# One transformer layer: two attention groups, squared-ReLU feed-forward, RMS norms

A Trainium2 kernel in Tile, and a series of changes to it. Each change is traced through the code, then its result is given.

The kernel projects Q, K and V from the normed input, runs two kinds of windowed attention, applies the output projection, and ends with a squared-ReLU feed-forward and a final RMS norm. Operands are split into a high and a low F32R part, and each projection and feed-forward product takes three matmuls in `mm3`. Attention is cut into units: `first` issues score matmuls and exponentials, `second` issues transposes (`turn`) and value matmuls (`apply`), and `interleave` mixes one unit's `second` with a later unit's `first` and with projection steps from `fill`. Every TensorE instruction goes through `pe`, which chains it behind the one before it, so TensorE runs in the order of the code. Other ordering comes from tile dependencies, from the edges that `load` adds behind marked loads, and from limited slots, above all those of the tags `pg`, `P`, `PT`, `S` and `w`.

## The inputs

The reference program's inputs, by name, type and shape:

~~~text
x: float32 [1, 1024, 1024]
norm1_g: float32 [1, 1024]
w_in: float32 [1, 1024, 2304]
sinks_a: float32 [1, 8]
rel_bias_b: float32 [1, 8, 257]
out_norm_a_g: float32 [1, 512]
out_norm_b_g: float32 [1, 512]
w_out: float32 [1, 1024, 1024]
norm2_g: float32 [1, 1024]
w_ff1: float32 [1, 1024, 4096]
w_ff2: float32 [1, 4096, 1024]
final_norm_g: float32 [1024]
~~~

## The kernel

This version passes the check below.

~~~python
from contextlib import ExitStack
import concourse.bass as bass
import concourse.tile as tile
from concourse import mybir
from concourse._compat import with_exitstack
from concourse.masks import make_identity
F32 = mybir.dt.float32
F32R = mybir.dt.float32r
AF = mybir.ActivationFunctionType
ALU = mybir.AluOpType
PSUM = bass.MemoryType.PSUM
DRAM = bass.MemoryType.DRAM
P = 128
SEQ = 1024
D = 1024
NK = D // P
TB = SEQ // P
HALF = 512
DFF = 4096
NF = DFF // P
HD = 64
EPS = 1e-6
NEG = -1e30
BIG = 3e38
QA0, KA0, VA0, QB0, KB0, VB0 = 0, 512, 640, 768, 1280, 1792
NPAGES = 35
FG = 2
LOOK_AHEAD = 2
START_FILL = 3
A_FILL = 7
B_FILL = (11, 14)
LAST_FILL = ((9, 9), (13, 12))
POOL_NORM = ((1, 0), (1, 1))
@with_exitstack
def kernel_body(
    ctx: ExitStack,
    tc: tile.TileContext,
    x: bass.AP,
    xT: bass.AP,
    norm1_g: bass.AP,
    w_in: bass.AP,
    sinks: bass.AP,
    relb: bass.AP,
    dist: bass.AP,
    og: bass.AP,
    w_out: bass.AP,
    norm2_g: bass.AP,
    w_ff1: bass.AP,
    w_ff2: bass.AP,
    final_g: bass.AP,
    out: bass.AP,
):
    nc = tc.nc
    cp = ctx.enter_context(tc.tile_pool(name="cp", bufs=1))
    main = ctx.enter_context(tc.tile_pool(name="main", bufs=1))
    small = ctx.enter_context(tc.tile_pool(name="small", bufs=4))
    dp = ctx.enter_context(tc.tile_pool(name="dp", bufs=1, space=DRAM))
    def f(ap):
        return ap.bitcast(F32)
    def page(shape, name, dt=F32R):
        return main.tile(shape, dt, tag="pg", bufs=NPAGES, name=name)
    def stage(shape, name):
        return main.tile(shape, F32, tag="ws", bufs=3, name=name)
    ident = cp.tile([P, P], F32, name="ident")
    make_identity(nc, ident)
    ones = cp.tile([P, 1], F32, name="ones")
    nc.vector.memset(ones, 1.0)
    eps4 = cp.tile([P, 1], F32, name="eps4")
    nc.vector.memset(eps4, EPS / 4)
    nsink = cp.tile([P, 8], F32, name="nsink")
    psink = cp.tile([P, 8], F32, name="psink")
    ogc = cp.tile([P, 8], F32, name="ogc")
    g1c = cp.tile([P, 8], F32, name="g1c")
    nc.scalar.dma_start(g1c, norm1_g)
    warm = cp.tile([P, 1], F32, name="warm")
    nc.scalar.activation(warm, eps4, AF.Sqrt)
    last_load = [None]
    def load(dst, src, mark=False):
        ins = nc.sync.dma_start(dst, src)
        if last_load[0] is not None:
            dep = mybir.DependencyInfo(mybir.DependencyClass.NoSync, mybir.DependencyReason.DATA)
            tc.add_manual_dep(ins.ins, last_load[0], dep, reason="program order")
        if mark:
            last_load[0] = ins.ins.name
    pe_order = {"on": False, "last": None}
    def pe(ins):
        if pe_order["on"]:
            if pe_order["last"] is not None:
                dep = mybir.DependencyInfo(mybir.DependencyClass.NoSync, mybir.DependencyReason.DATA)
                tc.add_manual_dep(ins.ins, pe_order["last"], dep, reason="program order")
            pe_order["last"] = ins.ins.name
    def matmul(*args, **kw):
        pe(nc.tensor.matmul(*args, **kw))
    def transpose(*args):
        pe(nc.tensor.transpose(*args))
    def split_l(engine, lo, full, hi):
        engine.tensor_tensor(lo, full, f(hi), ALU.subtract)
    def rstd(ss, n, width, name, r=None):
        if r is None:
            r = small.tile([P, width], F32, tag=f"rs{width}", name=f"r_{name}")
        u = small.tile([P, width], F32, tag=f"ru{width}", name=f"u_{name}")
        w = small.tile([P, width], F32, tag=f"rw{width}", name=f"w_{name}")
        q = small.tile([P, width], F32, tag=f"rq{width}", name=f"q_{name}")
        nc.scalar.activation(u, ss, AF.Sqrt, bias=eps4, scale=1.0 / (4 * n))
        nc.vector.tensor_scalar(w, ss, 1.0 / (4 * n), EPS / 4, ALU.mult, ALU.add)
        nc.vector.reciprocal(q, u)
        nc.vector.tensor_tensor(w, w, q, ALU.mult)
        nc.vector.tensor_tensor(w, w, u, ALU.add)
        nc.vector.reciprocal(r, w)
        return r
    def mm3(ps, a, b, start, stop):
        matmul(ps, a[0], b[0], start=start, stop=False)
        matmul(ps, a[0], b[1], start=False, stop=False)
        matmul(ps, a[1], b[0], start=False, stop=stop)
    def load_weight(src, shape, name, low_engine, cuts=1, pieces=1):
        st = stage(shape, f"st_{name}")
        w = [page(shape, f"w{hl}_{name}") for hl in range(2)]
        def steps():
            n = shape[1] // cuts
            for i in range(0, shape[1], n):
                load(st[:, i : i + n], src[:, i : i + n])
                for j in range(i, i + n, n // pieces):
                    c = slice(j, j + n // pieces)
                    nc.scalar.activation(w[0][:, c], st[:, c], AF.Copy)
                    split_l(low_engine, w[1][:, c], st[:, c], w[0][:, c])
                yield
        if cuts > 1:
            return w, steps()
        for _ in steps():
            pass
        return w
    yd = dp.tile([8, P, SEQ], F32, name="yd")
    ap_ = ExitStack()
    sp_ = ExitStack()
    sp = sp_.enter_context(tc.tile_pool(name="sp", bufs=1))
    sps = sp_.enter_context(tc.tile_pool(name="sps", bufs=1, space=PSUM))
    r1 = cp.tile([P, TB], F32, name="r1")
    R1 = page([P, SEQ], "R1", F32)
    xT_src = xT.rearrange("(k p) s -> p k s", p=P)
    nT = [[[page([P, 2, HALF], f"nT{t}{hl}{g}") for g in range(4)] for hl in range(2)] for t in range(2)]
    xs = {}
    def load_xT(t, k):
        if k % 2 == 0:
            xs[t] = sp.tile([P, 2, HALF], F32, tag="xs", bufs=6, name=f"xs{t}{k // 2}")
        src = xs[t][:, k % 2]
        nc.sync.dma_start(src, xT_src[:, k, t * HALF : (t + 1) * HALF])
        gain = g1c[:, k : k + 1]
        hi, lo = (nT[t][hl][k // 2][:, k % 2] for hl in range(2))
        nc.scalar.activation(hi, src, AF.Copy, scale=gain)
        nc.vector.scalar_tensor_tensor(lo, src, gain, f(hi), ALU.mult, ALU.subtract)
    def token_scales(t):
        ss = small.tile([P, 4], F32, tag="ss4", name=f"ss1_{t}")
        for b in range(4):
            tb = 4 * t + b
            xr = sp.tile([P, D], F32, tag="xr", bufs=4, name=f"xr{tb}")
            load(xr, x[tb * P : (tb + 1) * P, :], True)
            nc.scalar.activation(xr, xr, AF.Square, accum_out=ss[:, b : b + 1])
        rstd(ss, D, 4, f"n1_{t}", r1[:, 4 * t : 4 * t + 4])
    def scales_along(t):
        tp = sps.tile([P, HALF], F32, tag="r", bufs=2, name=f"r1_{t}")
        for b in range(4):
            transpose(tp[:, b * P : (b + 1) * P], r1[:, 4 * t + b : 4 * t + b + 1].to_broadcast([P, P]), ident)
        nc.scalar.activation(R1[:, t * HALF : (t + 1) * HALF], tp, AF.Copy)
    def project(acc, w, t, ks=range(NK)):
        for k in ks:
            n = [nT[t][hl][k // 2][:, k % 2, :] for hl in range(2)]
            mm3(acc, (w[0][:, k], w[1][:, k]), n, k == 0, k == NK - 1)
    def place(acc, kind, name, dst, t, low_engine):
        if name == "vA":
            st = page([P, 2, HALF], f"ts_{name}_{t}")
        else:
            st = main.tile([P, 2, HALF], F32R, tag="tst", bufs=2, name=f"ts_{name}_{t}")
        c = slice(t * HALF, (t + 1) * HALF)
        if kind == "v":
            nc.vector.tensor_tensor(f(st[:, 0]), acc, R1[:, c], ALU.mult)
            return lambda *where: turn_v(st, name, dst, t, *where)
        if kind[0] == "q":
            nc.vector.scalar_tensor_tensor(f(st[:, 1]), acc, HD**-0.5, R1[:, c], ALU.mult, ALU.mult)
        else:
            nc.vector.tensor_tensor(f(st[:, 1]), acc, R1[:, c], ALU.mult)
        nc.scalar.activation(st[:, 0], f(st[:, 1]), AF.Copy)
        if kind[0] == "q":
            split_l(low_engine, st[:, 1], f(st[:, 1]), st[:, 0])
            for s in range(2):
                flip = s if kind == "q" else int(kind[1])
                for hl in range(2):
                    half = hl ^ flip
                    nc.sync.dma_start(f(dst[s][half * HD : (half + 1) * HD, c]), f(st[s * HD : (s + 1) * HD, hl]))
        else:
            split_l(low_engine, dst[2][:, c], f(st[:, 1]), st[:, 0])
            for s in range(2):
                for rep in range(2):
                    nc.sync.dma_start(f(dst[s][rep * HD : (rep + 1) * HD, c]), f(st[s * HD : (s + 1) * HD, 0]))
    def turn_v(st, name, dst, t, psum, tag, bufs):
        tp = psum.tile([P, 4, 2, HD], F32, tag=tag, bufs=bufs, name=f"vt_{name}_{t}")
        for b in range(4):
            transpose(tp[:, b].rearrange("p a c -> p (a c)"), f(st[:, 0, b * P : (b + 1) * P]), ident)
        hi = dst[t][:, :, :, :HD]
        nc.scalar.activation(hi, tp, AF.Copy)
        split_l(nc.vector, dst[t][:, :, :, HD:], tp, hi)
    def proj_weight(c0, name, low_engine, *cuts):
        return load_weight(w_in[:, c0 : c0 + P].rearrange("(k p) c -> p k c", p=P), [P, NK, P], name, low_engine, *cuts)
    def new_q(name):
        return [page([P, SEQ], f"Q{name}{s}") for s in range(2)]
    def new_k(name):
        return [page([P, SEQ], f"K{name}{s}") for s in range(3)]
    def new_v(name):
        return [page([P, 4, 2, 2 * HD], f"V{name}{t}") for t in range(2)]
    def in_proj(c0, kind, name, dst, new):
        w = proj_weight(c0, name, nc.gpsimd)
        yield
        later = None
        for t in range(2):
            acc = aps.tile([P, HALF], F32, tag="w", bufs=3, name=f"ip_{name}_{t}")
            for k in range(NK):
                project(acc, w, t, (k,))
                if k == 2 and later:
                    later(aps, "w", 3)
                if k == NK - 1:
                    if t == 0:
                        dst.extend(new(name))
                    later = place(acc, kind, name, dst, t, nc.gpsimd)
                yield
        if later:
            yield
            yield
            later(aps, "w", 3)
    dve, pool = nc.vector, nc.gpsimd
    KA, VA, Q = new_k("A"), new_v("A"), new_q("A0")
    first = [("k", KA0, "kA", KA), ("q0", QA0, "qA0", Q), ("v", VA0, "vA", VA)]
    def load_steps(plan):
        for work in plan:
            if isinstance(work, int):
                load_xT(0, work)
            else:
                next(work)
    pe_order["on"] = True
    wk, k_steps = proj_weight(KA0, "kA", dve, 4)
    wq, q_steps = proj_weight(QA0, "qA0", pool, 2)
    load_steps([0, k_steps, 1, k_steps, 2, 3, k_steps, q_steps, 4, 5, k_steps, 6, q_steps, 7])
    wts = [wk, wq, proj_weight(VA0, "vA", pool)]
    token_scales(0)
    for k in range(NK):
        load_xT(1, k)
    token_scales(1)
    def first_acc(n, t):
        return sps.tile([P, HALF], F32, tag="ip", bufs=6, name=f"ip_{first[n][2]}_{t}")
    def first_place(n, t, acc):
        kind, _, name, dst = first[n]
        return place(acc, kind, name, dst, t, nc.vector)
    accs = [first_acc(n, 0) for n in range(3)]
    for n, ks in ((0, range(6)), (1, range(4)), (0, (6, 7)), (1, range(4, 8)), (2, range(8))):
        project(accs[n], wts[n], 0, ks)
    scales_along(0)
    turns = [first_place(n, 0, accs[n]) for n in range(3)]
    accs = [first_acc(n, 1) for n in range(3)]
    project(accs[0], wts[0], 1)
    project(accs[1], wts[1], 1)
    Qs = [Q, [], [], []]
    ahead_A1 = in_proj(QA0 + P, "q0", "qA1", Qs[1], new_q)
    next(ahead_A1)
    project(accs[2], wts[2], 1, (0, 1))
    turns[2](sps, "r", 2)
    project(accs[2], wts[2], 1, (2, 3))
    scales_along(1)
    first_place(0, 1, accs[0])
    first_place(1, 1, accs[1])
    project(accs[2], wts[2], 1, range(4, NK))
    turn_last = first_place(2, 1, accs[2])
    sp_.close()
    aps = ap_.enter_context(tc.tile_pool(name="aps", bufs=1, space=PSUM, reuse_waits="tile"))
    at = ap_.enter_context(tc.tile_pool(name="at", bufs=1, reuse_waits="tile"))
    padF = [at.tile([P, 2, 2 * P], F32R, name=f"padF{i}") for i in range(1)]
    padL = [at.tile([P, 2, 2 * P], F32R, name=f"padL{i}") for i in range(2)]
    for T in padF:
        nc.gpsimd.memset(f(T[:, :, P:]), 0.0)
    for T in padL:
        nc.gpsimd.memset(f(T[:, :, :P]), 0.0)
    pad_count = [0, 0]
    def window(kind, i):
        nb = min(i, 1 if kind == "A" else 4) + 1
        return i - nb + 1, nb * P
    def scores(kind, i, Q, K, flip, S):
        k0, n = window(kind, i)
        if n > 512:
            parts = [(S[:, 0, :320], 0, 320), (S[:, 1, :320], 320, 320)]
        else:
            w = max(n, 2 * P)
            parts = [(S[:, 0, :w], 0, w)]
        low = slice(flip * HD, (flip + 1) * HD)
        for hl in range(2):
            rows = low if hl else slice(0, P)
            for dst, o, w in parts:
                matmul(
                    dst, Q[rows, i * P : (i + 1) * P], K[hl][rows, k0 * P + o : k0 * P + o + w],
                    start=hl == 0, stop=hl == 1,
                )
    def exponentials(kind, i, bias, init, S, pr, nm, sm):
        k0, n = window(kind, i)
        w = (2 if kind == "A" else 5) * P
        bs = bias[:, w - n : w]
        if n > 512:
            v = lambda a: a.rearrange("p (a b) -> p a b", a=2)
            nc.vector.tensor_tensor_reduce(v(pr[:, :n]), S[:, :, :320], v(bs), -1.0, init, ALU.add, ALU.min, nm)
        else:
            nc.vector.tensor_tensor_reduce(pr[:, :n], S[:, 0, :n], bs, -1.0, init, ALU.add, ALU.min, nm)
        nc.scalar.activation(pr[:, :n], pr[:, :n], AF.Exp, bias=nm, scale=-1.0, accum_out=sm)
        return k0, n, pr
    def stats(name):
        return [small.tile([P, 4], F32, tag=t, name=f"{t}_{name}") for t in ("nm", "sm", "rc")]
    def split_transposed(tp, T, lo, hi):
        nc.scalar.activation(T[:, 0, lo:hi], tp, AF.Copy)
        split_l(nc.vector, T[:, 1, lo:hi], tp, T[:, 0, lo:hi])
    sq = {}
    class Pair:
        def __init__(self, kind, j, Q, K, V, y=None):
            self.kind, self.j, self.Q, self.K, self.V, self.y = kind, j, Q, K, V, y
            self.m = j if kind == "A" else 4 + j
            self.bias, self.out = [], {}
        def biases(self):
            if self.bias:
                return self.bias
            for s in range(2):
                h = 2 * self.j + s
                b = at.tile([P, 5 * P], F32, tag="bias", bufs=2, name=f"b_{self.kind}{h}")
                if self.kind == "A":
                    far = b[:, 2 * P : 4 * P]
                    nc.sync.dma_start(far, dist)
                    nc.gpsimd.tensor_scalar(b[:, : 2 * P], far, 2.0 ** -(h + 1), None, ALU.mult)
                else:
                    nc.sync.dma_start(b, relb[h])
                    nc.gpsimd.memset(b[:HD, 5 * P - HD :], NEG)
                    nc.gpsimd.memset(b[HD:, :HD], NEG)
                self.bias.append(b)
            return self.bias
        def rows(self, t):
            if t not in self.out:
                self.out[t] = (
                    at.tile([P, HALF], F32, tag="Y", bufs=2, name=f"Y{self.m}_{t}"),
                    at.tile([P, HALF], F32, tag="yc", bufs=1, name=f"yc{self.m}_{t}"),
                )
            return self.out[t]
        def finish(self, t):
            Y, yc = self.out[t]
            c = slice(t * HALF, (t + 1) * HALF)
            if self.j == 0 and t == 0:
                sq[self.kind] = page([P, SEQ], f"sq{self.kind}", F32)
            acc = sq[self.kind][:, c]
            if self.j == 0:
                nc.gpsimd.tensor_tensor(acc, Y, Y, ALU.mult)
            elif self.m == 7 and t == 1:
                nc.scalar.activation(yc, Y, AF.Square)
                nc.vector.tensor_tensor(acc, acc, yc, ALU.add)
            else:
                nc.gpsimd.tensor_tensor(yc, Y, Y, ALU.mult)
                nc.gpsimd.tensor_tensor(acc, acc, yc, ALU.add)
            if self.y is None:
                nc.sync.dma_start(yd[self.m, :, c], Y)
            else:
                split_y(self.y, c, Y, self.m)
    class UnitA:
        def __init__(self, pair, i0):
            self.pair, self.i0, self.name = pair, i0, f"A{pair.j}_{i0}"
            self.first = [lambda s=s: self.score(s) for s in range(2)]
            self.second = [lambda: self.turn(0), lambda: self.turn(1), lambda: self.apply(0), lambda: self.apply(1)]
            self.P = {}
            self.T = {}
            self.banks = [[x for x in ((i0 - 1, (0,)), (i0 + 1, (1,))) if x[0] >= 0], [(i0, (0, 1))]]
        def score(self, s):
            p, j = self.pair, self.pair.j
            if s == 0:
                self.nm, self.sm, self.rc = stats(self.name)
                self.S = aps.tile([P, 2, 2, 2 * P], F32, tag="S", bufs=2, name=f"S_{self.name}")
            pt = at.tile([P, 5 * P], F32, tag="P", bufs=6, name=f"P_{self.name}_{s}")
            h = 2 * j + s
            for b in range(2):
                scores("A", self.i0 + b, p.Q[s], (p.K[j // 2], p.K[2]), j // 2, self.S[:, s, b : b + 1])
            for b in range(2):
                c = slice(2 * s + b, 2 * s + b + 1)
                self.P[b, s] = exponentials(
                    "A", self.i0 + b, p.biases()[s], nsink[:, h : h + 1],
                    self.S[:, s, b : b + 1], pt[:, b * 2 * P : (b + 1) * 2 * P], self.nm[:, c], self.sm[:, c],
                )
            if s == 0:
                return
            es = small.tile([P, 2, 2], F32, tag="es", name=f"es_{self.name}")
            sink = psink[:, 2 * j : 2 * j + 2].unsqueeze(2).to_broadcast([P, 2, 2])
            nc.vector.tensor_tensor(es, self.nm.rearrange("p (a b) -> p a b", a=2), sink, ALU.add)
            nc.scalar.activation(es, es, AF.Exp)
            nc.vector.tensor_tensor(self.sm, self.sm, es.rearrange("p a b -> p (a b)"), ALU.add)
            nc.vector.reciprocal(self.rc, self.sm)
            for (b, s), (k0, n, q) in self.P.items():
                engine = nc.gpsimd if (b, s) in POOL_NORM else nc.vector
                engine.tensor_scalar(q[:, :n], q[:, :n], self.rc[:, 2 * s + b : 2 * s + b + 1], None, ALU.mult)
        def turn(self, u):
            tp = aps.tile([P, HALF], F32, tag="w", bufs=3, name=f"pt_{self.name}_{u}")
            T = self.T[u] = at.tile([P, 2, HALF], F32R, tag="PT", bufs=3, name=f"T_{self.name}_{u}")
            col = 0
            for kb, qs in self.banks[u]:
                for b in qs:
                    for s in range(2):
                        k0, _, q = self.P[b, s]
                        transpose(tp[:, col : col + P], q[:, (kb - k0) * P : (kb - k0 + 1) * P], ident)
                        col += P
            split_transposed(tp[:, :col], T, 0, col)
        def apply(self, u):
            p = self.pair
            if u == 0:
                self.av = aps.tile([P, 2, 2, P], F32, tag="av", bufs=1, name=f"av_{self.name}")
            av = self.av.rearrange("p a b c -> p (a b c)")
            col = 0
            for n, (kb, qs) in enumerate(self.banks[u]):
                w = 2 * P * len(qs)
                for hl in range(2):
                    matmul(
                        av[:, qs[0] * 2 * P : qs[0] * 2 * P + w], p.V[kb // 4][:, kb % 4, p.j // 2],
                        self.T[u][:, hl, col : col + w],
                        start=u == 0 and n == 0 and hl == 0, stop=u == 1 and hl == 1, skip_group_check=True,
                    )
                col += w
            if u == 0:
                return
            ym, yc = p.rows(self.i0 // 4)
            c = slice(self.i0 % 4 * P, (self.i0 % 4 + 2) * P)
            v = lambda a: a.rearrange("p (a b) -> p a b", a=2)
            for s in range(2):
                row = slice(s * HD, (s + 1) * HD)
                nc.scalar.activation(v(yc[row, c]), self.av[HD:, :, s, :], AF.Copy)
                nc.vector.tensor_tensor(v(ym[row, c]), self.av[:HD, :, s, :], v(yc[row, c]), ALU.add)
            if self.i0 % 4 == 2:
                p.finish(self.i0 // 4)
    class UnitB:
        def __init__(self, pair, s, t):
            self.pair, self.s, self.t, self.h = pair, s, t, 2 * pair.j + s
            self.i0, self.name = 4 * t, f"B{self.h}_{t}"
            self.kbs = list(range(max(0, self.i0 - 4), self.i0 + 4))
            self.first = [lambda b=b: self.score(b) for b in range(4)]
            self.second = [lambda n=n: self.step(n) for n in range(len(self.kbs) + 2)]
            self.P = {}
            self.T = {}
        def score(self, b):
            p, h = self.pair, self.h
            if b == 0:
                self.nm, self.sm, self.rc = stats(self.name)
            c = slice(b, b + 1)
            S = aps.tile([P, 2, 512], F32, tag="S", bufs=2, name=f"S_{self.name}_{b}")
            pt = at.tile([P, 5 * P], F32, tag="P", bufs=6, name=f"P_{self.name}_{b}")
            scores("B", self.i0 + b, p.Q[self.s], (p.K[self.s], p.K[2]), self.s, S)
            k0, n, q = self.P[self.i0 + b] = exponentials(
                "B", self.i0 + b, p.biases()[self.s], BIG, S, pt, self.nm[:, c], self.sm[:, c],
            )
            nc.vector.reciprocal(self.rc[:, c], self.sm[:, c])
            nc.vector.tensor_scalar(q[:, :n], q[:, :n], self.rc[:, c], None, ALU.mult)
        def step(self, n):
            if n < len(self.kbs):
                self.turn(self.kbs[n])
            if n > 1:
                self.apply(self.kbs[n - 2])
        def span(self, kb):
            return range(max(kb, self.i0), min(kb + 4, self.i0 + 3) + 1)
        def turn(self, kb):
            qs = self.span(kb)
            w = len(qs) * P
            tp = aps.tile([P, HALF], F32, tag="w", bufs=3, name=f"pt_{self.name}_{kb}")
            for n, i in enumerate(qs):
                k0, _, q = self.P[i]
                transpose(tp[:, n * P : (n + 1) * P], q[:, (kb - k0) * P : (kb - k0 + 1) * P], ident)
            c0 = (qs[0] - self.i0) * P
            if w == P:
                front = c0 == 0
                pads = padF if front else padL
                T = pads[pad_count[front] % len(pads)]
                pad_count[front] += 1
                lo = 0 if front else P
                c0 -= lo
                split_transposed(tp[:, :w], T, lo, lo + P)
                w = 2 * P
            else:
                T = at.tile([P, 2, HALF], F32R, tag="PT", bufs=3, name=f"T_{self.name}_{kb}")
                split_transposed(tp[:, :w], T, 0, w)
            self.T[kb] = (T, c0, w)
        def apply(self, kb):
            p = self.pair
            first, last = kb == self.kbs[0], kb == self.kbs[-1]
            if first:
                self.av = aps.tile([P, HALF], F32, tag="av", bufs=1, name=f"av_{self.name}")
            T, c0, w = self.T[kb]
            for hl in range(2):
                matmul(
                    self.av[:, c0 : c0 + w], p.V[kb // 4][:, kb % 4, self.s], T[:, hl, :w],
                    start=first and hl == 0, stop=last and hl == 1, skip_group_check=True,
                )
            if not last:
                return
            ym, yc = p.rows(self.t)
            row = slice(self.s * HD, (self.s + 1) * HD)
            nc.scalar.activation(ym[row], self.av[:HD], AF.Copy)
            nc.scalar.activation(yc[row], self.av[HD:], AF.Copy)
            if self.s:
                engine = nc.vector if p.m == 7 and self.t == 1 else nc.gpsimd
                engine.tensor_tensor(ym, ym, yc, ALU.add)
                p.finish(self.t)
    def split_y(y, c, src, m):
        gain = ogc[:, m : m + 1]
        nc.scalar.activation(y[0][:, c], src, AF.Copy, scale=gain)
        nc.vector.scalar_tensor_tensor(y[1][:, c], src, gain, f(y[0][:, c]), ALU.mult, ALU.subtract)
    def group_rstd(kind, psum, tag, bufs, r):
        ps = psum.tile([P, TB], F32, tag=tag, bufs=bufs, name=f"ss_{kind}")
        for tb in range(TB):
            matmul(ps[:, tb : tb + 1], sq[kind][:, tb * P : (tb + 1) * P], ones, start=True, stop=True)
        return rstd(ps, HALF, TB, f"g{kind}", r)
    nc.scalar.dma_start(ogc, og)
    nc.scalar.dma_start(psink, sinks.partition_broadcast(P))
    nc.vector.tensor_scalar(nsink, psink, -1.0, None, ALU.mult)
    def load_y(m):
        st = stage([P, SEQ], f"sty{m}")
        nc.sync.dma_start(st, yd[m])
        y = [page([P, SEQ], f"y{hl}_{m}") for hl in range(2)]
        split_y(y, slice(0, SEQ), st, m)
        return y
    def out_weight(m):
        return load_weight(w_out[m * P : (m + 1) * P, :], [P, D], f"o{m}", pool)
    hres = []
    def out_proj(ys, ws, rr, tb, dh, psum, tag, bufs, name):
        c = slice(dh * HALF, (dh + 1) * HALF)
        h = hres[tb][:, c]
        ps = psum.tile([P, HALF], F32, tag=tag, bufs=bufs, name=f"op_{name}_{tb}_{dh}")
        for q, (y, w) in enumerate(zip(ys, ws)):
            mm3(
                ps, [v[:, tb * P : (tb + 1) * P] for v in y], [v[:, c] for v in w],
                q == 0, q == 3,
            )
            if q == 3:
                nc.vector.scalar_tensor_tensor(h, ps, rr[:, tb : tb + 1], h, ALU.mult, ALU.add)
            yield
    class Filler:
        def __init__(self):
            self.queue = []
            self.due = 0.0
        def add(self, name, work, started=False):
            self.queue.append([name, work, started])
        def ready(self, n):
            for item in self.queue[:n]:
                if not item[2]:
                    next(item[1])
                    item[2] = True
        def step(self):
            while self.queue:
                self.ready(2)
                try:
                    next(self.queue[0][1])
                    return
                except StopIteration:
                    self.queue.pop(0)
        def steps(self, n):
            self.due += n
            while self.due >= 1:
                self.due -= 1
                self.step()
        def finish(self, name):
            while any(q[0] == name for q in self.queue):
                self.step()
    def interleave(unit, nexts, n_fill):
        rows = len(unit.second)
        done = 0
        for r, work in enumerate(unit.second):
            work()
            while done * rows < len(nexts) * (r + 1):
                nexts[done]()
                done += 1
            fill.steps(n_fill / rows)
    def out_proj_a():
        ys, ws = [], []
        for m in range(4):
            ys.append(load_y(m))
            ws.append(out_weight(m))
        yield
        for tb in range(TB):
            hres.append(page([P, D], f"h{tb}", F32))
            nc.sync.dma_start(hres[tb], x[tb * P : (tb + 1) * P, :])
            for dh in range(2):
                yield from out_proj(ys, ws, rA, tb, dh, aps, "w", 3, "A")
    fill = Filler()
    units = []
    fill.add("A1", ahead_A1, True)
    for j in range(4):
        if j > 1:
            fill.add(f"A{j}", in_proj(QA0 + j * P, f"q{j // 2}", f"qA{j}", Qs[j], new_q))
        pair = Pair("A", j, Qs[j], KA, VA)
        units += [(UnitA(pair, i0), f"A{j}", A_FILL) for i0 in range(0, TB, 2)]
    y7 = [page([P, SEQ], f"y{hl}_7") for hl in range(2)]
    for j in range(4):
        Q, K, V = [], [], []
        fill.add(f"B{j}", in_proj(KB0 + j * P, "k", f"kB{j}", K, new_k))
        fill.add(f"B{j}", in_proj(QB0 + j * P, "q", f"qB{j}", Q, new_q))
        fill.add(f"B{j}", in_proj(VB0 + j * P, "v", f"vB{j}", V, new_v))
        pair = Pair("B", j, Q, K, V, y7 if j == 3 else None)
        units += [(UnitB(pair, s, t), f"B{j}", B_FILL[t] if j < 3 else LAST_FILL[t][s]) for t in range(2) for s in range(2)]
    fill.add("out", out_proj_a())
    ahead = []
    def look_ahead(n):
        while len(ahead) < n and todo:
            unit, name, _ = todo.pop(0)
            fill.finish(name)
            ahead.append(unit)
            yield from unit.first
    todo = list(units)
    for n, piece in enumerate(look_ahead(LOOK_AHEAD)):
        piece()
        fill.steps(START_FILL)
        if n == 1:
            turn_last(aps, "w", 3)
    for unit, name, n_fill in units:
        if unit.name == "B2_0":
            rA = group_rstd("A", aps, "w", 3, None)
        ahead.remove(unit)
        interleave(unit, list(look_ahead(LOOK_AHEAD if unit.name[0] == "A" else 1)), n_fill)
    fill.finish("out")
    rB = small.tile([P, TB], F32, tag="rB", bufs=1, name="rB")
    ap_.close()
    mp = ctx.enter_context(tc.tile_pool(name="mp", bufs=1, reuse_waits="tile"))
    mps = ctx.enter_context(tc.tile_pool(name="mps", bufs=1, space=PSUM, reuse_waits="tile"))
    def page2(shape, name):
        return mp.tile(shape, F32R, tag="pg2", bufs=8, name=name)
    g2b = mp.tile([P, D], F32, tag="gb", name="g2b")
    nc.sync.dma_start(g2b, norm2_g.partition_broadcast(P))
    r2 = cp.tile([P, TB], F32, name="r2")
    n2T = []
    def norm2(tb):
        h = hres[tb]
        tmp = main.tile([P, D], F32, tag="tst", bufs=2, name=f"n2_{tb}")
        nc.vector.tensor_tensor(tmp, h, g2b, ALU.mult)
        t, c = tb // 4, slice((tb % 4) * P, (tb % 4 + 1) * P)
        if tb % 4 == 0:
            new = page if t == 0 else page2
            n2T.append([[new([P, 2, HALF], f"n2T{t}{hl}{g}") for g in range(4)] for hl in range(2)])
        for g in range(2):
            tp = mps.tile([P, 4, P], F32, tag="f2", bufs=2, name=f"tp_{tb}_{g}")
            for k in range(4):
                transpose(tp[:, k, :], tmp[:, (4 * g + k) * P : (4 * g + k + 1) * P], ident)
            for q in range(2):
                hi, lo = (n2T[t][hl][2 * g + q][:, :, c] for hl in range(2))
                nc.scalar.activation(hi, tp[:, 2 * q : 2 * q + 2], AF.Copy)
                split_l(nc.vector, lo, tp[:, 2 * q : 2 * q + 2], hi)
        ss = small.tile([P, 1], F32, tag="ss", name=f"ss2_{tb}")
        junk = main.tile([P, D], F32, tag="tst", bufs=2, name=f"jk_{tb}")
        nc.scalar.activation(junk, h, AF.Square, accum_out=ss)
        nc.vector.tensor_scalar(ss, ss, 1.0 / D, EPS, ALU.mult, ALU.add)
        nc.vector.reciprocal(r2[:, tb : tb + 1], ss)
    ys, ws = [], []
    for m in range(4, 8):
        ys.append(load_y(m) if m < 7 else y7)
        ws.append(out_weight(m))
    def out_proj_b(tb):
        return [out_proj(ys, ws, rB, tb, dh, mps, "mm", 4, "B") for dh in range(2)]
    def run(steps, n=4):
        for _ in range(n):
            next(steps)
    head = out_proj_b(0) + out_proj_b(1)[:1]
    for steps in head:
        run(steps, 3)
    group_rstd("B", mps, "f2", 2, rB)
    for steps in head:
        run(steps, 1)
    run(out_proj_b(1)[1])
    norm2(0)
    for tb in range(2, TB):
        for steps in out_proj_b(tb):
            run(steps)
        norm2(tb - 1)
    def w1(fi):
        src = w_ff1[:, fi * P : (fi + 1) * P].rearrange("(k p) c -> p k c", p=P)
        return load_weight(src, [P, NK, P], f"f1_{fi}", pool, 1, 2)
    def hidden(fi):
        return [page([P, SEQ], f"u{hl}_{fi}") for hl in range(2)]
    def ff1(fi, t, w, u):
        ps = mps.tile([P, HALF], F32, tag="mm", bufs=4, name=f"f1_{fi}_{t}")
        for k in range(NK):
            n = [n2T[t][hl][k // 2][:, k % 2, :] for hl in range(2)]
            mm3(ps, (w[0][:, k], w[1][:, k]), n, k == 0, k == NK - 1)
        c = slice(t * HALF, (t + 1) * HALF)
        rl = mp.tile([P, HALF], F32, tag="rl", bufs=3, name=f"rl_{fi}_{t}")
        nc.scalar.activation(rl, ps, AF.Relu)
        nc.vector.scalar_tensor_tensor(rl, ps, 0.0, rl, ALU.max, ALU.mult)
        nc.scalar.activation(u[0][:, c], rl, AF.Copy)
        split_l(nc.vector, u[1][:, c], rl, u[0][:, c])
    def w2(fi):
        return load_weight(w_ff2[fi * P : (fi + 1) * P, :], [P, D], f"f2_{fi}", pool)
    gfb = []
    def ff2(us, ws):
        for tb in range(TB):
            ps = mps.tile([P, 2, HALF], F32, tag="f2", bufs=2, name=f"f2_{tb}")
            for dh in range(2):
                ff2_block(ps[:, dh], us, ws, tb, slice(dh * HALF, (dh + 1) * HALF))
            h = hres[tb]
            nc.vector.scalar_tensor_tensor(
                h, ps.rearrange("p a b -> p (a b)"), r2[:, tb : tb + 1], h, ALU.mult, ALU.add
            )
    def ff2_block(ps, us, ws, tb, c):
        for q, (u, w) in enumerate(zip(us, ws)):
            mm3(
                ps, [v[:, tb * P : (tb + 1) * P] for v in u], [v[:, c] for v in w],
                q == 0, q == len(us) - 1,
            )
    def ff2_final(us, ws):
        for tb in range(TB):
            h = hres[tb]
            tmp = main.tile([P, D], F32, tag="tst", bufs=2, name=f"fo_{tb}")
            base = eps4
            cuts = [0, 512, 1024] if tb < TB - 1 else [0, 512, 768, 1024]
            for n, (lo, hi) in enumerate(zip(cuts, cuts[1:])):
                c = slice(lo, hi)
                ps = mps.tile([P, hi - lo], F32, tag="mm", bufs=4, name=f"fl_{tb}_{n}")
                ff2_block(ps, us, ws, tb, c)
                nc.vector.scalar_tensor_tensor(h[:, c], ps, r2[:, tb : tb + 1], h[:, c], ALU.mult, ALU.add)
                ss = small.tile([P, 1], F32, tag="ssf", bufs=6, name=f"ssf_{tb}_{n}")
                nc.scalar.activation(tmp[:, c], h[:, c], AF.Square, accum_out=ss)
                nc.vector.tensor_tensor(h[:, c], h[:, c], gfb[0][:, c], ALU.mult)
                if hi < D:
                    part = small.tile([P, 1], F32, tag="bsf", bufs=4, name=f"bsf_{tb}_{n}")
                    nc.vector.tensor_scalar(part, ss, 1.0 / (4 * D), base, ALU.mult, ALU.add)
                    base = part
            u, w, q, r = (small.tile([P, 1], F32, tag=f"{t}f", name=f"{t}f_{tb}") for t in "uwqr")
            nc.scalar.activation(u, ss, AF.Sqrt, bias=base, scale=1.0 / (4 * D))
            nc.vector.tensor_scalar(w, ss, 1.0 / (4 * D), base, ALU.mult, ALU.add)
            nc.vector.reciprocal(q, u)
            nc.vector.scalar_tensor_tensor(w, w, q, u, ALU.mult, ALU.add)
            nc.vector.reciprocal(r, w)
            for dh in range(2):
                c = slice(dh * HALF, (dh + 1) * HALF)
                if dh:
                    nc.scalar.activation(tmp[:, c], h[:, c], AF.Copy, scale=r)
                else:
                    nc.vector.tensor_scalar(tmp[:, c], h[:, c], r, None, ALU.mult)
                nc.sync.dma_start(out[tb * P : (tb + 1) * P, c], tmp[:, c])
    groups = [range(g, g + FG) for g in range(0, NF - 4, FG)] + [range(NF - 4, NF)]
    pending = None
    for g in groups:
        if pending is None:
            w1s = [w1(fi) for fi in g]
            us = [hidden(fi) for fi in g]
            for t in range(2):
                for n, fi in enumerate(g):
                    ff1(fi, t, w1s[n], us[n])
                    if (t, n) == (0, 0):
                        norm2(TB - 1)
        else:
            us = []
            for fi in g:
                w, u = w1(fi), hidden(fi)
                for t in range(2):
                    ff1(fi, t, w, u)
                us.append(u)
        ws = [w2(fi) for fi in g]
        if pending:
            ff2(*pending)
        pending = (us, ws)
        if g is groups[0]:
            gfb.append(mp.tile([P, D], F32, tag="gb", name="gfb"))
            nc.sync.dma_start(gfb[0], final_g.partition_broadcast(P))
    ff2_final(*pending)
_INS = [
    "x", "xT", "norm1_g", "w_in", "sinks_a", "relb", "dist", "og", "w_out", "norm2_g", "w_ff1", "w_ff2", "final_norm_g",
]
def _lay_out(inputs):
    import numpy as np
    a = {n: np.ascontiguousarray(v) for n, v in inputs.items()}
    rel = a["rel_bias_b"][0]
    far = np.repeat(rel[:, 256:], 512, axis=1)
    ext = np.concatenate([far, rel[:, 255:0:-1]], axis=1)
    band = np.stack([ext[:, 127 - p : 127 - p + 640] for p in range(128)], axis=1)
    d = -np.abs(128 + np.arange(128)[:, None] - np.arange(256)[None, :]).astype(np.float32)
    d[:64, 192:] = NEG
    d[64:, :64] = NEG
    og = np.concatenate([a["out_norm_a_g"][0], a["out_norm_b_g"][0]]).reshape(8, 128).T
    lay = {
        "x": a["x"][0], "xT": a["x"][0].T, "norm1_g": a["norm1_g"][0].reshape(8, 128).T, "w_in": a["w_in"][0], "sinks_a": a["sinks_a"][0],
        "relb": band, "dist": d, "og": og, "w_out": a["w_out"][0], "norm2_g": a["norm2_g"][0],
        "w_ff1": a["w_ff1"][0], "w_ff2": a["w_ff2"][0], "final_norm_g": a["final_norm_g"],
    }
    return {n: np.ascontiguousarray(lay[n]) for n in _INS}
def build(arrays):
    import concourse.bacc as _bacc
    nc = _bacc.Bacc("TRN2", target_bir_lowering=False, num_devices=1)
    args = [nc.dram_tensor(f"in_{n}_dram", arrays[n].shape, F32, kind="ExternalInput").ap() for n in _INS]
    args.append(nc.dram_tensor("out_0_dram", (SEQ, D), F32, kind="ExternalOutput").ap())
    with tile.TileContext(nc, schedule_with_timeline_sim=True) as tc:
        kernel_body(tc, *args)
    return nc
def kernel(**inputs):
    from concourse.bass_utils import run_bass_kernel_spmd as _run
    arrays = _lay_out(inputs)
    nc = build(arrays)
    r = _run(nc, [{f"in_{n}_dram": v for n, v in arrays.items()}], core_ids=[0])
    return r.results[0]["out_0_dram"].reshape(1, SEQ, D)
~~~

## The check

Each version is built for the chip and then run in the instruction-level simulator with its race detector on. The run must end, and the outputs must be finite and agree with the reference within bounds. A version can fail by a data race (a PSUM bank conflict among them), a semaphore race, a deadlock, NaN or inf, wrong values, a read of memory that it has not written, or a refusal by the build. The simulator fills memory that was never written with NaN and refuses most reads of bytes that still belong to an earlier tile. Tile gives a tile its slot at its first write; tiles of one tag take their slots in the order in which the code first writes them, while other ready work may be reordered; a deadlock over slots is found when the kernel is built.

## Change 1, to the kernel above

~~~diff
--- before.py
+++ after.py
@@ -29,7 +29,8 @@
 START_FILL = 3
 A_FILL = 7
 B_FILL = (11, 14)
-LAST_FILL = ((9, 9), (13, 12))
+LAST_FILL = ((12, 9), (12, 10))
+NEXT_AT = {(4, 2): (1, 2), (6, 4): (1, 1, 2, 2), (10, 4): (1, 3, 4, 7)}
 POOL_NORM = ((1, 0), (1, 1))
 @with_exitstack
 def kernel_body(
@@ -244,17 +245,18 @@
         load_xT(1, k)
     token_scales(1)
     def first_acc(n, t):
-        return sps.tile([P, HALF], F32, tag="ip", bufs=6, name=f"ip_{first[n][2]}_{t}")
+        return sps.tile([P, HALF], F32, tag=f"ip{n}{t}", bufs=1, name=f"ip_{first[n][2]}_{t}")
     def first_place(n, t, acc):
         kind, _, name, dst = first[n]
         return place(acc, kind, name, dst, t, nc.vector)
     accs = [first_acc(n, 0) for n in range(3)]
     for n, ks in ((0, range(6)), (1, range(4)), (0, (6, 7)), (1, range(4, 8)), (2, range(8))):
         project(accs[n], wts[n], 0, ks)
+    accs0, accs = accs, [first_acc(n, 1) for n in range(3)]
+    project(accs[0], wts[0], 1, (0, 1))
     scales_along(0)
-    turns = [first_place(n, 0, accs[n]) for n in range(3)]
-    accs = [first_acc(n, 1) for n in range(3)]
-    project(accs[0], wts[0], 1)
+    turns = [first_place(n, 0, accs0[n]) for n in range(3)]
+    project(accs[0], wts[0], 1, range(2, NK))
     project(accs[1], wts[1], 1)
     Qs = [Q, [], [], []]
     ahead_A1 = in_proj(QA0 + P, "q0", "qA1", Qs[1], new_q)
@@ -519,7 +521,7 @@
         split_y(y, slice(0, SEQ), st, m)
         return y
     def out_weight(m):
-        return load_weight(w_out[m * P : (m + 1) * P, :], [P, D], f"o{m}", pool)
+        return load_weight(w_out[m * P : (m + 1) * P, :], [P, D], f"o{m}", pool, 1, 2)
     hres = []
     def out_proj(ys, ws, rr, tb, dh, psum, tag, bufs, name):
         c = slice(dh * HALF, (dh + 1) * HALF)
@@ -562,6 +564,7 @@
                 self.step()
     def interleave(unit, nexts, n_fill):
         rows = len(unit.second)
+        at_row = NEXT_AT.get((rows, len(nexts)), [n * rows // len(nexts) for n in range(len(nexts))])
         done = 0
         for r, work in enumerate(unit.second):
             work()
@@ -714,8 +717,8 @@
                 ff2_block(ps, us, ws, tb, c)
                 nc.vector.scalar_tensor_tensor(h[:, c], ps, r2[:, tb : tb + 1], h[:, c], ALU.mult, ALU.add)
                 ss = small.tile([P, 1], F32, tag="ssf", bufs=6, name=f"ssf_{tb}_{n}")
-                nc.scalar.activation(tmp[:, c], h[:, c], AF.Square, accum_out=ss)
-                nc.vector.tensor_tensor(h[:, c], h[:, c], gfb[0][:, c], ALU.mult)
+                nc.scalar.activation(ps, h[:, c], AF.Square, accum_out=ss)
+                nc.vector.tensor_tensor(tmp[:, c], h[:, c], gfb[0][:, c], ALU.mult)
                 if hi < D:
                     part = small.tile([P, 1], F32, tag="bsf", bufs=4, name=f"bsf_{tb}_{n}")
                     nc.vector.tensor_scalar(part, ss, 1.0 / (4 * D), base, ALU.mult, ALU.add)
@@ -729,9 +732,9 @@
             for dh in range(2):
                 c = slice(dh * HALF, (dh + 1) * HALF)
                 if dh:
-                    nc.scalar.activation(tmp[:, c], h[:, c], AF.Copy, scale=r)
+                    nc.scalar.activation(tmp[:, c], tmp[:, c], AF.Copy, scale=r)
                 else:
-                    nc.vector.tensor_scalar(tmp[:, c], h[:, c], r, None, ALU.mult)
+                    nc.vector.tensor_scalar(tmp[:, c], tmp[:, c], r, None, ALU.mult)
                 nc.sync.dma_start(out[tb * P : (tb + 1) * P, c], tmp[:, c])
     groups = [range(g, g + FG) for g in range(0, NF - 4, FG)] + [range(NF - 4, NF)]
     pending = None
~~~

The change gives each first-projection accumulator its own PSUM tag, starts half 1 before `scales_along(0)`, alters `LAST_FILL`, splits `out_weight` casts, computes an unused `at_row`, and reroutes `ff2_final` through `ps` and `tmp`. Two things are to be checked: whether `tmp` holds the gained residual, with `ps` already consumed when Square overwrites it, and whether six `ip` banks plus two `r` banks fit PSUM.

In `ff2_final`, `nc.vector.scalar_tensor_tensor(h[:, c], ps, ...)` moves the sums from `ps` into `h`. `nc.scalar.activation(ps, h[:, c], AF.Square, accum_out=ss)` reads that `h`, so it follows the only read of the sums; the Trainium skill's PSUM page lets ScalarE write 4-byte elements there. `ss` still sums squares of the ungained residual. The next line writes `tmp[:, c]` as `h` times `gfb[0]`, and the cuts cover columns 0 to 1024. `r` is formed after the last cut, and both scalings multiply that `tmp` in place. The output is residual times gain times `r`.

Each `ip` tile is 512 F32, one 2 KiB bank. Six tags of one buffer plus two `r` buffers make eight banks, all that PSUM has. The two early `k` steps write half 1's own bank and need only weights and `load_xT(1, k)`; `accs0` keeps half 0 for `first_place`.

The loop in `interleave` never reads `at_row`, so scores keep their rows. `LAST_FILL` sums to 43 steps before and after; `fill.finish(name)` has ended the B3 projections by then, so these are steps of `out_proj_a`, whose 24 pages fit in `NPAGES` beside the pair's seven, the two of `y7` and `sqB` at any row.

Verdict: it passes the check.

Result: the version passed the check.

## Change 2, to the kernel above

~~~diff
--- before.py
+++ after.py
@@ -30,6 +30,7 @@
 A_FILL = 7
 B_FILL = (11, 14)
 LAST_FILL = ((9, 9), (13, 12))
+NEXT_AT = {(4, 2): (1, 2), (6, 4): (0, 1, 2, 3), (10, 4): (0, 2, 4, 6)}
 POOL_NORM = ((1, 0), (1, 1))
 @with_exitstack
 def kernel_body(
@@ -251,10 +252,11 @@
     accs = [first_acc(n, 0) for n in range(3)]
     for n, ks in ((0, range(6)), (1, range(4)), (0, (6, 7)), (1, range(4, 8)), (2, range(8))):
         project(accs[n], wts[n], 0, ks)
+    accs0, accs = accs, [first_acc(n, 1) for n in range(3)]
+    project(accs[0], wts[0], 1, (0, 1))
     scales_along(0)
-    turns = [first_place(n, 0, accs[n]) for n in range(3)]
-    accs = [first_acc(n, 1) for n in range(3)]
-    project(accs[0], wts[0], 1)
+    turns = [first_place(n, 0, accs0[n]) for n in range(3)]
+    project(accs[0], wts[0], 1, range(2, NK))
     project(accs[1], wts[1], 1)
     Qs = [Q, [], [], []]
     ahead_A1 = in_proj(QA0 + P, "q0", "qA1", Qs[1], new_q)
@@ -519,7 +521,7 @@
         split_y(y, slice(0, SEQ), st, m)
         return y
     def out_weight(m):
-        return load_weight(w_out[m * P : (m + 1) * P, :], [P, D], f"o{m}", pool)
+        return load_weight(w_out[m * P : (m + 1) * P, :], [P, D], f"o{m}", pool, 1, 2)
     hres = []
     def out_proj(ys, ws, rr, tb, dh, psum, tag, bufs, name):
         c = slice(dh * HALF, (dh + 1) * HALF)
@@ -562,10 +564,11 @@
                 self.step()
     def interleave(unit, nexts, n_fill):
         rows = len(unit.second)
+        at_row = NEXT_AT.get((rows, len(nexts)), [n * rows // len(nexts) for n in range(len(nexts))])
         done = 0
         for r, work in enumerate(unit.second):
             work()
-            while done * rows < len(nexts) * (r + 1):
+            while done < len(nexts) and at_row[done] <= r:
                 nexts[done]()
                 done += 1
             fill.steps(n_fill / rows)
~~~

The change places the looked-ahead unit's scores by the `NEXT_AT` table, starts half 1 of the first projection before `scales_along(0)`, and casts `out_weight` in two pieces. Two things are to be checked: whether every score in `interleave` gets its `P` and `S` slots without needing a later PE instruction, and whether `accs0` and the new `accs` can hold all six `ip` slots at once.

Each row of `interleave` calls `work()` before its scores. A running B unit holds four of six `P` tiles, so the next unit's scores 0 and 1 find two free. With six rows, `span` ends the first two tiles at `turn(0)` and `turn(1)`, rows 0 and 1, and scores 2 and 3 come at rows 2 and 3. With ten rows those tiles end at rows 4 and 5, and scores 2 and 3 come at rows 4 and 6. Three A units hold two tiles each, six.

The pair `(4, 4)` is not in the table and gets rows 0 to 3. Under A3_4, B0_0 takes two free tiles and the two that `turn(1)` frees. Under A3_6, `turn(1)` frees two for B1_0's scores 0 and 1; scores 2 and 3 fill the two `S` slots and wait, and TensorE goes on to B0_0's turns, which free two more.

Tag `ip` has six buffers, and `accs0` and `accs` are three tiles each. Six banks plus two `r` banks make eight. The early steps `(0, 1)` and then `range(2, NK)` form one accumulation in its own bank.

Verdict: it passes the check.

Result: the version passed the check.

## Change 3, to the kernel above

~~~diff
--- before.py
+++ after.py
@@ -29,7 +29,8 @@
 START_FILL = 3
 A_FILL = 7
 B_FILL = (11, 14)
-LAST_FILL = ((9, 9), (13, 12))
+LAST_FILL = ((12, 9), (12, 10))
+NEXT_AT = {(4, 2): (1, 2), (6, 4): (1, 1, 2, 2), (10, 4): (1, 3, 4, 7)}
 POOL_NORM = ((1, 0), (1, 1))
 @with_exitstack
 def kernel_body(
@@ -244,7 +245,7 @@
         load_xT(1, k)
     token_scales(1)
     def first_acc(n, t):
-        return sps.tile([P, HALF], F32, tag="ip", bufs=6, name=f"ip_{first[n][2]}_{t}")
+        return sps.tile([P, HALF], F32, tag=f"ip{n}{t}", bufs=1, name=f"ip_{first[n][2]}_{t}")
     def first_place(n, t, acc):
         kind, _, name, dst = first[n]
         return place(acc, kind, name, dst, t, nc.vector)
@@ -562,10 +563,11 @@
                 self.step()
     def interleave(unit, nexts, n_fill):
         rows = len(unit.second)
+        at_row = NEXT_AT.get((rows, len(nexts)), [n * rows // len(nexts) for n in range(len(nexts))])
         done = 0
         for r, work in enumerate(unit.second):
             work()
-            while done * rows < len(nexts) * (r + 1):
+            while done < len(nexts) and at_row[done] <= r:
                 nexts[done]()
                 done += 1
             fill.steps(n_fill / rows)
~~~

The change issues the looked-ahead unit's scores at rows from `NEXT_AT`, gives each first-projection accumulator its own single-buffer tag, and alters `LAST_FILL`. Two things are to be checked: whether the six `P` and two `S` slots free up in PE program order for scores at those rows, and whether the new `LAST_FILL` keeps `out_proj_a`'s `hres` pages within `NPAGES` alongside the live B pages.

A running B unit holds four of six `P` tiles, and the next unit's scores 0 and 1 take the other two. In six rows `span` ends its first two tiles at rows 0 and 1, and scores 2 and 3 come at row 2. In ten rows they end at rows 4 and 5, and scores 2 and 3 come at rows 4 and 7. Three A units use two tiles each. For `(4, 4)` the rows are 0 to 3: under A3_6, `turn(1)` frees two tiles for B1_0's scores 0 and 1, and scores 2 and 3 wait in the two `S` slots while TensorE reaches B0_0's `turn(0)` and `turn(1)`, which free two more.

`fill.finish(name)` ends the B3 projections before that pair's scores, so `nT` and `R1` are done. `sqA` is last read at `B2_0`. The pair then holds seven Q, K and V pages, `y7` two, `sqB` one; `out_proj_a` takes eight `y`, eight weight and eight `hres` pages. That is 34 of 35 for any `LAST_FILL`.

Six single-buffer `ip` tags and two `r` buffers fill the eight PSUM banks.

Verdict: it passes the check.

Result: the version passed the check.

## Change 4, to the kernel above

~~~diff
--- before.py
+++ after.py
@@ -729,9 +729,9 @@
             for dh in range(2):
                 c = slice(dh * HALF, (dh + 1) * HALF)
                 if dh:
-                    nc.scalar.activation(tmp[:, c], h[:, c], AF.Copy, scale=r)
+                    nc.scalar.activation(tmp[:, c], tmp[:, c], AF.Copy, scale=r)
                 else:
-                    nc.vector.tensor_scalar(tmp[:, c], h[:, c], r, None, ALU.mult)
+                    nc.vector.tensor_scalar(tmp[:, c], tmp[:, c], r, None, ALU.mult)
                 nc.sync.dma_start(out[tb * P : (tb + 1) * P, c], tmp[:, c])
     groups = [range(g, g + FG) for g in range(0, NF - 4, FG)] + [range(NF - 4, NF)]
     pending = None
~~~

The change makes the last scaling by `r` in `ff2_final` read `tmp[:, c]` in place, where it read `h[:, c]`. Two things are to be checked: whether `tmp[:, c]` holds the residual multiplied by `gfb[0]` when it is scaled, and whether each half of `tmp` is fully written across the `cuts` before the scaling and the DMA to `out` use it.

Three lines in the loop over `cuts` touch the two buffers. `scalar_tensor_tensor` forms the residual in `h[:, c]`. `nc.scalar.activation(tmp[:, c], h[:, c], AF.Square, accum_out=ss)` then writes the squares of that residual into `tmp[:, c]`. `nc.vector.tensor_tensor(h[:, c], h[:, c], gfb[0][:, c], ALU.mult)` puts the gained residual back into `h`. No line carries `h` over to `tmp`, so at the scaling `tmp[:, c]` holds the square of the residual without the gain. Both branches multiply it by `r`, and the DMA sends `r` times the square where `r` times residual times gain is due. The gained `h` has no reader left.

The cuts are 0, 512, 1024, and for the last block 0, 512, 768, 1024, so the Square lines write every column of `tmp`. `r` is computed after the last of them, and each DMA reads `tmp` after its half is scaled. Nothing unwritten is read and no order is broken; the values alone are wrong. Every block `tb` is affected: no output can be negative, and large residuals come out far too large.

Verdict: it gives wrong values.

Result: the version gave wrong values.

~~~text
output 0 (1, 1024, 1024): relative error 1.206e+01 (under 2e-2 is asked for); farthest at (0, 368, 18): 557.1583251953125 for -15.115460395812988
~~~

## Change 5, on top of change 2

~~~diff
--- before.py
+++ after.py
@@ -30,7 +30,6 @@
 A_FILL = 7
 B_FILL = (11, 14)
 LAST_FILL = ((9, 9), (13, 12))
-NEXT_AT = {(4, 2): (1, 2), (6, 4): (0, 1, 2, 3), (10, 4): (0, 2, 4, 6)}
 POOL_NORM = ((1, 0), (1, 1))
 @with_exitstack
 def kernel_body(
@@ -521,7 +520,7 @@
         split_y(y, slice(0, SEQ), st, m)
         return y
     def out_weight(m):
-        return load_weight(w_out[m * P : (m + 1) * P, :], [P, D], f"o{m}", pool, 1, 2)
+        return load_weight(w_out[m * P : (m + 1) * P, :], [P, D], f"o{m}", pool)
     hres = []
     def out_proj(ys, ws, rr, tb, dh, psum, tag, bufs, name):
         c = slice(dh * HALF, (dh + 1) * HALF)
@@ -564,11 +563,10 @@
                 self.step()
     def interleave(unit, nexts, n_fill):
         rows = len(unit.second)
-        at_row = NEXT_AT.get((rows, len(nexts)), [n * rows // len(nexts) for n in range(len(nexts))])
         done = 0
         for r, work in enumerate(unit.second):
             work()
-            while done < len(nexts) and at_row[done] <= r:
+            while done * rows < len(nexts) * (r + 1):
                 nexts[done]()
                 done += 1
             fill.steps(n_fill / rows)
~~~

The change removes `NEXT_AT` and restores the original spacing rule in `interleave` and the single-piece `out_weight`, while the early start of half 1 stays. Two things are to be checked: whether the first matmuls of half 1 can precede `scales_along(0)` in PE order with six `ip` slots in use, and whether the restored loop issues every entry of `nexts` with `P` and `S` slots obtainable.

Tag `ip` has six buffers, and `accs0` and `accs` are six tiles of one bank each; with two `r` buffers that is eight banks. `project(accs[0], wts[0], 1, (0, 1))` needs `wts[0]` and the first `nT[1]` pages, which `load_xT(1, k)` fills by DMA, ScalarE and VectorE with no wait on TensorE. So these matmuls can stand before the transposes of `scales_along(0)`. The rest, `range(2, NK)`, continues the same group in its own bank: `start` is set only at `k == 0`.

`done * rows < len(nexts) * (r + 1)` becomes `done < len(nexts)` in the last row, so every score is issued. For six rows and four scores the rows are 0, 1, 3, 4; for ten they are 0, 2, 5, 7. Two `P` tiles are free at the start, and the running unit's first two end at rows 0 and 1, or 4 and 5, before scores 2 and 3. For `(4, 4)` one score goes with each row: under A3_6, `turn(1)` serves B1_0's scores 0 and 1, while scores 2 and 3 sit in the two `S` slots until B0_0's `turn(0)` and `turn(1)` free their tiles.

Verdict: it passes the check.

Result: the version passed the check.

## Change 6, to the kernel above

~~~diff
--- before.py
+++ after.py
@@ -28,7 +28,7 @@
 LOOK_AHEAD = 2
 START_FILL = 3
 A_FILL = 7
-B_FILL = (11, 14)
+B_FILL = (10, 15)
 LAST_FILL = ((9, 9), (13, 12))
 POOL_NORM = ((1, 0), (1, 1))
 @with_exitstack
@@ -270,6 +270,7 @@
     sp_.close()
     aps = ap_.enter_context(tc.tile_pool(name="aps", bufs=1, space=PSUM, reuse_waits="tile"))
     at = ap_.enter_context(tc.tile_pool(name="at", bufs=1, reuse_waits="tile"))
+    dbase = at.tile([P, 2 * P], F32, name="dbase")
     padF = [at.tile([P, 2, 2 * P], F32R, name=f"padF{i}") for i in range(1)]
     padL = [at.tile([P, 2, 2 * P], F32R, name=f"padL{i}") for i in range(2)]
     for T in padF:
@@ -324,9 +325,7 @@
                 h = 2 * self.j + s
                 b = at.tile([P, 5 * P], F32, tag="bias", bufs=2, name=f"b_{self.kind}{h}")
                 if self.kind == "A":
-                    far = b[:, 2 * P : 4 * P]
-                    nc.sync.dma_start(far, dist)
-                    nc.gpsimd.tensor_scalar(b[:, : 2 * P], far, 2.0 ** -(h + 1), None, ALU.mult)
+                    nc.gpsimd.tensor_scalar(b[:, : 2 * P], dbase, 2.0 ** -(h + 1), None, ALU.mult)
                 else:
                     nc.sync.dma_start(b, relb[h])
                     nc.gpsimd.memset(b[:HD, 5 * P - HD :], NEG)
@@ -371,7 +370,7 @@
             if s == 0:
                 self.nm, self.sm, self.rc = stats(self.name)
                 self.S = aps.tile([P, 2, 2, 2 * P], F32, tag="S", bufs=2, name=f"S_{self.name}")
-            pt = at.tile([P, 5 * P], F32, tag="P", bufs=6, name=f"P_{self.name}_{s}")
+            pt = at.tile([P, 5 * P], F32, tag="P", bufs=5, name=f"P_{self.name}_{s}")
             h = 2 * j + s
             for b in range(2):
                 scores("A", self.i0 + b, p.Q[s], (p.K[j // 2], p.K[2]), j // 2, self.S[:, s, b : b + 1])
@@ -394,7 +393,7 @@
                 engine.tensor_scalar(q[:, :n], q[:, :n], self.rc[:, 2 * s + b : 2 * s + b + 1], None, ALU.mult)
         def turn(self, u):
             tp = aps.tile([P, HALF], F32, tag="w", bufs=3, name=f"pt_{self.name}_{u}")
-            T = self.T[u] = at.tile([P, 2, HALF], F32R, tag="PT", bufs=3, name=f"T_{self.name}_{u}")
+            T = self.T[u] = at.tile([P, 2, HALF], F32R, tag="PT", bufs=2, name=f"T_{self.name}_{u}")
             col = 0
             for kb, qs in self.banks[u]:
                 for b in qs:
@@ -435,7 +434,7 @@
             self.i0, self.name = 4 * t, f"B{self.h}_{t}"
             self.kbs = list(range(max(0, self.i0 - 4), self.i0 + 4))
             self.first = [lambda b=b: self.score(b) for b in range(4)]
-            self.second = [lambda n=n: self.step(n) for n in range(len(self.kbs) + 2)]
+            self.second = [lambda n=n: self.step(n) for n in range(len(self.kbs) + 1)]
             self.P = {}
             self.T = {}
         def score(self, b):
@@ -444,7 +443,7 @@
                 self.nm, self.sm, self.rc = stats(self.name)
             c = slice(b, b + 1)
             S = aps.tile([P, 2, 512], F32, tag="S", bufs=2, name=f"S_{self.name}_{b}")
-            pt = at.tile([P, 5 * P], F32, tag="P", bufs=6, name=f"P_{self.name}_{b}")
+            pt = at.tile([P, 5 * P], F32, tag="P", bufs=5, name=f"P_{self.name}_{b}")
             scores("B", self.i0 + b, p.Q[self.s], (p.K[self.s], p.K[2]), self.s, S)
             k0, n, q = self.P[self.i0 + b] = exponentials(
                 "B", self.i0 + b, p.biases()[self.s], BIG, S, pt, self.nm[:, c], self.sm[:, c],
@@ -454,8 +453,8 @@
         def step(self, n):
             if n < len(self.kbs):
                 self.turn(self.kbs[n])
-            if n > 1:
-                self.apply(self.kbs[n - 2])
+            if n > 0:
+                self.apply(self.kbs[n - 1])
         def span(self, kb):
             return range(max(kb, self.i0), min(kb + 4, self.i0 + 3) + 1)
         def turn(self, kb):
@@ -476,7 +475,7 @@
                 split_transposed(tp[:, :w], T, lo, lo + P)
                 w = 2 * P
             else:
-                T = at.tile([P, 2, HALF], F32R, tag="PT", bufs=3, name=f"T_{self.name}_{kb}")
+                T = at.tile([P, 2, HALF], F32R, tag="PT", bufs=2, name=f"T_{self.name}_{kb}")
                 split_transposed(tp[:, :w], T, 0, w)
             self.T[kb] = (T, c0, w)
         def apply(self, kb):
@@ -509,6 +508,7 @@
         for tb in range(TB):
             matmul(ps[:, tb : tb + 1], sq[kind][:, tb * P : (tb + 1) * P], ones, start=True, stop=True)
         return rstd(ps, HALF, TB, f"g{kind}", r)
+    nc.scalar.dma_start(dbase, dist)
     nc.scalar.dma_start(ogc, og)
     nc.scalar.dma_start(psink, sinks.partition_broadcast(P))
     nc.vector.tensor_scalar(nsink, psink, -1.0, None, ALU.mult)
~~~

The change loads `dist` once into `dbase`, cuts `P` to five and `PT` to two buffers, shortens UnitB's turn-to-apply lag to one row, and alters `B_FILL`. Two things are to be checked: whether scores issued ahead at the A-to-B transition can get `P` and `S` slots without waiting on later PE turns, and whether two `PT` slots cover the tiles live between `turn` and `apply`.

`P` has five buffers, and four rows with four scores give one score per row. While A3_4 runs, A3_4 and A3_6 hold two tiles each. B0_0's score 0 takes the fifth, `turn(1)` of A3_4 frees two for scores 1 and 2, and score 3 waits with its sums in `S`. While A3_6 runs, B1_0's score 0 fills the other `S` tile; `turn(1)` of A3_6 frees two `P` tiles, for B0_0's score 3 and B1_0's score 0.

Now B0_0 holds four `P` tiles and B1_0 one. B1_0's scores 1 and 2 fill both `S` tiles, and their `tensor_tensor_reduce` waits for `P`. Score 3's matmuls need an `S` slot, which only those reductions release. The next `P` tile comes from `turn(0)` of B0_0, whose transposes `pe` chains behind score 3's matmuls. `S` waits on `P`, `P` on the turn, the turn on `S`: the circle is closed.

Row `n` of a B unit makes `T` for `n` and applies `n - 1`, and an A unit makes two, so two `PT` slots cover the live tiles.

Verdict: it deadlocks.

Result: the version deadlocked.

~~~text
DeadlockException: Deadlock detected!
Tile b_B2_2498 (needed by I-2499, InstDMACopy from kernel.py::330) is waiting for a slot of tag 'bias' of pool 'at' (bufs=2); all of that tag's slots are held by b_B0_1908, b_B1_1912.
Tile st_kB3_2785 (needed by I-2788, InstDMACopy from kernel.py::79) is waiting for a slot of tag 'ws' of pool 'main' (bufs=3); all of that tag's slots are held by st_kB2_2156, st_qB2_2366, st_vB2_2569.
Tile P_B1_0_1_2032 (needed by I-2035, InstCustomDveAnt from kernel.py::307) is waiting for a slot of tag 'P' of pool 'at' (bufs=5); all of that tag's slots are held by P_B0_0_0_1905, P_B0_0_1_1932, P_B0_0_2_1951, P_B0_0_3_1988, P_B1_0_0_2013.
[cut]
~~~

## Change 7, on top of change 1

~~~diff
--- before.py
+++ after.py
@@ -29,8 +29,8 @@
 START_FILL = 3
 A_FILL = 7
 B_FILL = (11, 14)
-LAST_FILL = ((12, 9), (12, 10))
-NEXT_AT = {(4, 2): (1, 2), (6, 4): (1, 1, 2, 2), (10, 4): (1, 3, 4, 7)}
+LAST_FILL = ((9, 9), (13, 12))
+NEXT_AT = {(4, 2): (1, 2), (6, 4): (0, 1, 2, 3), (10, 4): (0, 2, 4, 6)}
 POOL_NORM = ((1, 0), (1, 1))
 @with_exitstack
 def kernel_body(
@@ -568,7 +568,7 @@
         done = 0
         for r, work in enumerate(unit.second):
             work()
-            while done * rows < len(nexts) * (r + 1):
+            while done < len(nexts) and at_row[done] <= r:
                 nexts[done]()
                 done += 1
             fill.steps(n_fill / rows)
~~~

The change puts `LAST_FILL` back to its original values, gives `NEXT_AT` new rows for the B units, and makes `interleave` issue scores at `at_row`. Two things are to be checked: whether each score's `P` slot is released by turns issued no later than its row in `NEXT_AT`, and whether the two `S` slots suffice where the look-ahead scores a B unit before its predecessor's turns.

Scores follow `work()` in each row. In a six-row unit the next unit's scores come at rows 0, 1, 2, 3. The running unit holds four of six `P` tiles, so scores 0 and 1 use the two free ones; `span` ends its first two tiles at `turn(0)` and `turn(1)`, rows 0 and 1, ahead of scores 2 and 3. In a ten-row unit those tiles are read up to rows 4 and 5, and scores 2 and 3 stand at rows 4 and 6. A unit of kind A, scored at rows 1 and 2, adds two tiles to the four held.

B1_0 is scored while A3_6 runs, before any turn of B0_0, at the default rows 0 to 3. A3_6 holds two `P` tiles and B0_0 four. `turn(1)` at row 1 frees two for scores 0 and 1, whose reductions then release both `S` slots. Scores 2 and 3 take those two slots and wait for `P`. No further score stands before B0_0's turns, because B0_0 has an empty `nexts`. TensorE reaches `turn(0)` and `turn(1)`, which free the two tiles.

`LAST_FILL` still sums to 43 steps.

Verdict: it passes the check.

Result: the version passed the check.
